# A change to a kernel

A Trainium2 kernel in Tile. Each change is traced through the code before it is run; then its result is given, and at the end why.

## The inputs

From the reference program:

~~~python
D_MODEL = 1024
BATCH = 1
SEQ = 256
DEPTH = 2
N_HEADS = 16
HEAD_DIM = D_MODEL // N_HEADS
Q_BLOCK = 128
MOBA_BLOCK = 256
MOBA_TOPK = 3
N_BUCKETS = 32
MAX_DISTANCE = 128
D_FF = 2816
N_EXPERTS = 8
TOP_K = 2
D_FF_EXPERT = 3584
N_DENSE = (DEPTH + 1) // 2
N_MOE = DEPTH // 2
RMS_EPS = 1e-6
NEG_BIG = -1e30
kernel_name = 'hybrid_stickbreak_moba_moe_block'
_drawn_inputs = setup_inputs
def setup_inputs(seed: int = 0) -> dict:
    key = jax.random.key(seed)
    ks = jax.random.split(key, 14)
    nrm = lambda k, shape, fan_in: jax.random.normal(k, shape, jnp.float32) * fan_in ** -0.5
    x = jax.random.normal(ks[0], (BATCH, SEQ, D_MODEL), jnp.float32)
    w_qkv = nrm(ks[1], (DEPTH, D_MODEL, 3 * D_MODEL), D_MODEL)
    w_o = nrm(ks[2], (DEPTH, D_MODEL, D_MODEL), D_MODEL)
    mixer_norm = 1.0 + 0.02 * jax.random.normal(ks[3], (DEPTH, D_MODEL), jnp.float32)
    ffn_norm = 1.0 + 0.02 * jax.random.normal(ks[4], (DEPTH, D_MODEL), jnp.float32)
    rel_bias = 0.5 * jax.random.normal(ks[5], (N_BUCKETS, N_HEADS), jnp.float32)
    w1 = nrm(ks[6], (N_DENSE, D_MODEL, D_FF), D_MODEL)
    w3 = nrm(ks[7], (N_DENSE, D_MODEL, D_FF), D_MODEL)
    w2 = nrm(ks[8], (N_DENSE, D_FF, D_MODEL), D_FF)
    router = nrm(ks[9], (N_MOE, D_MODEL, N_EXPERTS), D_MODEL)
    e_w1 = nrm(ks[10], (N_MOE, N_EXPERTS, D_MODEL, D_FF_EXPERT), D_MODEL)
    e_w3 = nrm(ks[11], (N_MOE, N_EXPERTS, D_MODEL, D_FF_EXPERT), D_MODEL)
    e_w2 = nrm(ks[12], (N_MOE, N_EXPERTS, D_FF_EXPERT, D_MODEL), D_FF_EXPERT)
    final_norm = 1.0 + 0.02 * jax.random.normal(ks[13], (D_MODEL,), jnp.float32)
    return {'x': x, 'w_qkv': w_qkv, 'w_o': w_o, 'mixer_norm': mixer_norm,
            'ffn_norm': ffn_norm, 'rel_bias': rel_bias, 'w1': w1, 'w3': w3, 'w2': w2,
            'router': router, 'e_w1': e_w1, 'e_w3': e_w3, 'e_w2': e_w2,
            'final_norm': final_norm}
def setup_inputs(seed=0):
    import zlib
    import numpy as np
    out = dict(_drawn_inputs(seed))
    spreads = {}
    factors = {}
    for name, (base, spread) in spreads.items():
        noise = np.random.default_rng([zlib.crc32(name.encode()), seed]).standard_normal(out[name].shape)
        drawn = base * np.exp(spread * noise) if base else spread * noise
        out[name] = __import__('jax').numpy.asarray(drawn.astype(out[name].dtype))
    for name, factor in factors.items():
        out[name] = (out[name] * factor).astype(out[name].dtype)
    return out
~~~

## The kernel

This version passes the check below. Parts that the changes do not touch are left out, as marked.

~~~python
import collections
import math
from contextlib import ExitStack
import concourse.bass as bass
import concourse.tile as tile
from concourse import mybir
from concourse.bass import ds
from concourse._compat import with_exitstack
F32 = mybir.dt.float32
F32R = mybir.dt.float32r
BF16 = mybir.dt.bfloat16
AF = mybir.ActivationFunctionType
ALU = mybir.AluOpType
PSUM = bass.MemoryType.PSUM
P = 128
D = 1024
S = 256
NB = S // P
NC = D // P
NH = 16
DH = 64
DFF = 2816
NE = 8
DFE = 3584
FC = 512
EPS = 1e-6
BIG = 1e30
N_BUCKETS = 32
MAX_DISTANCE = 128
RING = 9
RING1, RING2, RING3 = 1, 4, 3
GRAN = 2048
HALF = GRAN // 2
NV = 384
WARM = 6
WARMS = 1, 1, 1
MIDDLE = 6
PUMPS = (7, 7), (7, 7), (7, 7), (7, 7), (2, 3), (2, 3), (1, 3), (2, 2), (2, 2)
@with_exitstack
def block_kernel(ctx: ExitStack, tc: tile.TileContext, x, w_qkv, w_o, mixer_norm, ffn_norm,
                 rel_bias, w1, w3, w2, router, e_w1, e_w3, e_w2, final_norm, onehot, out):
    nc = tc.nc
    nc.scalar.preload_act_table_set("natural_log_exp_and_others")
    const = ctx.enter_context(tc.tile_pool(name="const", bufs=1))
    ring = ctx.enter_context(tc.tile_pool(name="ring", bufs=RING))
    split = ctx.enter_context(tc.tile_pool(name="split", bufs=4))
    act = ctx.enter_context(tc.tile_pool(name="act", bufs=1))
    small = ctx.enter_context(tc.tile_pool(name="small", bufs=2))
    psp = ctx.enter_context(tc.tile_pool(name="psp", bufs=1, space=PSUM))
    dramp = ctx.enter_context(tc.tile_pool(name="dramp", bufs=1, space=bass.MemoryType.DRAM))
    bank = [psp.tile([P, FC], F32, name=f"bank{i}") for i in range(8)]
    jobs = []
    def cols(w, f0, fn, nk=4):
        v = w.rearrange("(c p) f -> p c f", p=P)
        for c in range(0, NC, nk):
            jobs.append((v[:, c:c + nk, f0:f0 + fn], nk, fn))
    def rows(w, f0, fn):
        v = w[f0:f0 + fn].rearrange("(p j) d -> p j d", p=P)
        for j in range(0, fn // P, 2):
            jobs.append((v[:, j:j + 2], 2, D))
    def orows(w, r0, n=FC):
        v = w[r0:r0 + n].rearrange("(c p) d -> p c d", p=P)
        for j in range(0, n // P, 2):
            jobs.append((v[:, j:j + 2], 2, D))
    fcs = [(0, DFF % FC)] + [(f, FC) for f in range(DFF % FC, DFF, FC)]
    ecs = [(f, min(FC, DFE - f)) for f in range(0, DFE, FC)]
    for layer in range(2):
        for g in range(2):
            for part in range(3):
                cols(w_qkv[layer], part * D + g * FC, FC, 2 if (layer, g, part) == (0, 0, 0) else 4)
        for g in range(2):
            orows(w_o[layer], g * 512)
        if layer == 0:
            for i, (f0, fn) in enumerate(fcs):
                cols(w1[0], f0, fn, 4 if fn == FC else 8)
                cols(w3[0], f0, fn, 4 if fn == FC else 8)
                if i:
                    orows(w2[0], *fcs[i - 1])
            orows(w2[0], *fcs[-1])
    prev = None
    for e in range(NE):
        for f0, fn in ecs:
            cols(e_w1[0, e], f0, fn)
            cols(e_w3[0, e], f0, fn)
            if prev is not None:
                rows(e_w2[0, prev[0]], prev[1], prev[2])
            prev = (e, f0, fn)
# ... lines 88 to 91 left out
    def behind(*pairs):
        for a, b in pairs:
            if b is not None:
                tc.add_manual_dep(a.ins, b.ins.name,
                                  mybir.DependencyInfo(mybir.DependencyClass.NoSync,
                                                       mybir.DependencyReason.DATA),
                                  reason="issue order")
    held, recent = [None, None], [None]
    loaded, n_loaded, n_used = [], [0], [0]
    slots_of = collections.deque([ring] * RING)
    def more_ring(name, n, side=None):
        pool = tc.tile_pool(name=name, bufs=n, side=side, reuse_waits="tile")
        slots_of.extendleft([ctx.enter_context(pool)] * n)
        load_ahead()
    def load_next():
        src, nk, fn = jobs[n_loaded[0]]
        pool = slots_of.popleft()
        slots_of.append(pool)
        t = pool.tile([P, GRAN], F32, name="raw")
        nc.sync.dma_start(t[:, :nk * fn].rearrange("p (c f) -> p c f", f=fn), src)
        loaded.append(t)
        n_loaded[0] += 1
    def load_ahead():
        while n_loaded[0] < min(n_used[0] + len(slots_of), len(jobs)):
            load_next()
    def stream(n, g=None, hold=(None, None), free=2):
        got = taken = 0
        while got < n:
            load_ahead()
            t = loaded[n_used[0]]
            _, nk, fn = jobs[n_used[0]]
            n_used[0] += 1
            k = min(nk, HALF // fn)
            for c0 in range(0, nk, k):
                wh = split.tile([P, HALF], F32R, name="wh")
                wl = split.tile([P, HALF], F32R, name="wl")
                m = k * fn
                src = t[:, c0 * fn:c0 * fn + m]
                if g is None:
                    i0 = nc.scalar.activation(wh[:, :m], src, AF.Copy)
                    i1 = nc.vector.tensor_sub(wl[:, :m], src, wh[:, :m].bitcast(F32))
                    if taken >= free:
                        behind((i0, hold[0]), (i1, hold[1]))
                else:
                    for c in range(k):
                        cs = slice(c * fn, (c + 1) * fn)
                        gc = gcol[:, g, got + c0 + c:got + c0 + c + 1]
                        i0 = nc.scalar.activation(wh[:, cs], src[:, cs], AF.Copy, scale=gc)
                        i1 = nc.vector.scalar_tensor_tensor(
                            wl[:, cs], src[:, cs], gc, wh[:, cs].bitcast(F32), op0=ALU.mult,
                            op1=ALU.subtract)
                        if taken >= free:
                            behind((i0, hold[0]), (i1, hold[1]))
                recent[0] = i0
                taken += 1
                for c in range(k):
                    yield wh[:, c * fn:(c + 1) * fn], wl[:, c * fn:(c + 1) * fn]
            got += nk
        assert got == n
    def mm3(ps, s, m, start, stop):
        i0 = nc.tensor.matmul(ps, s[0], m[0], start=start, stop=False)
        nc.tensor.matmul(ps, s[0], m[1], start=False, stop=False)
        i1 = nc.tensor.matmul(ps, s[1], m[0], start=False, stop=stop)
        return i0, i1
    def split_out(src, h, l):
        return (nc.scalar.activation(h, src, AF.Copy),
                nc.vector.tensor_sub(l, src, h.bitcast(F32)))
    ht = [act.tile([P, D], F32, name=f"h{b}") for b in range(NB)]
    op = ctx.enter_context(tc.tile_pool(name="op", bufs=1))
    oh_t, ol_t = (op.tile([P, NC, S], F32R, name=n, bufs=1) for n in ("oh_t", "ol_t"))
    xpool = ExitStack()
    xp = xpool.enter_context(tc.tile_pool(name="xp", bufs=1, side="right"))
    layer0 = ExitStack()
    op0 = layer0.enter_context(tc.tile_pool(name="op0", bufs=2))
    grow = op0.tile([4 * NC, P], F32, name="grow", bufs=1)
    nc.scalar.dma_start(grow[:2 * NC], mixer_norm.rearrange("l (c p) -> (l c) p", p=P))
    nc.scalar.dma_start(grow[2 * NC:], ffn_norm.rearrange("l (c p) -> (l c) p", p=P))
    for b in range(NB):
        for hs in (slice(0, FC), slice(FC, D)):
            nc.sync.dma_start(ht[b][:, hs], x[0, b * P:(b + 1) * P, hs])
        load_next()
    ones = const.tile([P, P], BF16, name="ones")
    nc.vector.memset(ones, 1.0)
    def warm(n, ps, after=None):
        i0 = after
        for _ in range(n):
            i0 = nc.tensor.matmul(ps, ones, ones.unsqueeze(1).to_broadcast([P, 4, P]),
                                  start=True, stop=True)
            behind((i0, after))
        return i0
    warm(WARM, bank[6])
    ident = const.tile([P, P], F32, name="ident")
    nc.gpsimd.memset(ident, 0.0)
    nc.gpsimd.affine_select(out=ident, in_=ident, compare_op=ALU.not_equal, fill=1.0, base=0,
                            pattern=[[-1, P]], channel_multiplier=1)
    warm(4, bank[6], nc.tensor.transpose(bank[7][:, :4 * NC], grow, ident[:4 * NC, :4 * NC]))
    gcol = const.tile([P, 4, NC], F32, name="gcol")
    nc.vector.tensor_copy(gcol.rearrange("p n c -> p (n c)"), bank[7][:, :4 * NC])
    mhalf = const.tile([P, 1], F32, name="mhalf")
    nc.gpsimd.memset(mhalf, -0.5)
    stri = const.tile([P, P], BF16, name="stri")
    nc.gpsimd.memset(stri, 1.0)
    nc.gpsimd.affine_select(out=stri, in_=stri, compare_op=ALU.is_gt, fill=0.0, base=0,
                            pattern=[[1, P]], channel_multiplier=-1)
    iota = const.tile([P, P], BF16, name="iota")
    nc.gpsimd.iota(iota, pattern=[[1, P]], base=1, channel_multiplier=0,
                   allow_small_or_imprecise_dtypes=True)
    before = const.tile([P, NE, NE], BF16, name="before")
    nc.gpsimd.memset(before, 1.0)
    nc.gpsimd.affine_select(out=before, in_=before, compare_op=ALU.is_gt, fill=0.0, base=0,
                            pattern=[[1, NE], [-1, NE]], channel_multiplier=0)
    rv_d = dramp.tile([NH, P, NV], F32, name="rv_d")
    rb = op0.tile([N_BUCKETS, NH], F32, name="rb", bufs=1)
    nc.gpsimd.dma_start(rb, rel_bias)
    oh = op0.tile([N_BUCKETS, S], F32, name="oh", bufs=1)
    nc.gpsimd.dma_start(oh, onehot)
    rv = op0.tile([NH, NV], F32, name="rv", bufs=1)
    nc.gpsimd.memset(rv[:, S:], BIG)
    def bias_rows():
        nc.tensor.matmul(bank[7][:NH, :S], rb, oh, start=True, stop=True)
        nc.vector.tensor_scalar(rv[:, :S], bank[7][:NH, :S], -1.0, None, op0=ALU.mult)
    def bias_tile(pool, h0, n):
        t = pool.tile([P, n, S], F32, name="bias")
        src = bass.AP(tensor=rv_d.tensor, offset=rv_d.offset + h0 * P * NV + P - 1,
                      ap=[[NV - 1, P], [P * NV, n], [1, S]])
        nc.gpsimd.dma_start(t, src)
        return t
    hn = [act.tile([P, D], F32, name=f"hn{b}") for b in range(NB)]
    x_h = xp.tile([P, NB, NC, P], F32R, name="x_h")
    x_l = xp.tile([P, NB, NC, P], F32R, name="x_l")
    xh, xl = ([t[:, b] for b in range(NB)] for t in (x_h, x_l))
    rms = [[const.tile([P, 1], F32, name=f"rms{n}{b}") for b in range(NB)] for n in range(4)]
    def rnorm(b, n):
        ss = small.tile([P, 1], F32, name="ss")
        tmp = sp[1][:, :D] if n == 3 else hn[b]
        i0 = nc.scalar.activation(tmp, ht[b], AF.Square, accum_out=ss)
        ms = small.tile([P, 1], F32, name="ms")
        nc.vector.tensor_scalar(ms, ss, 1.0 / D, EPS, op0=ALU.mult, op1=ALU.add)
        nc.gpsimd.tensor_tensor(rms[n][b], ms, mhalf, op=ALU.pow)
        return i0
    turned_last = [None]
    def turn(b, i):
        ps = bank[3 + 2 * b + i]
        for c in range(4):
            turned_last[0] = nc.tensor.transpose(ps[:, c * P:(c + 1) * P],
                                ht[b][:, (4 * i + c) * P:(4 * i + c + 1) * P], ident)
        return ps
    def norm_t(b, n, rms_too=True):
        for i in range(2):
            i0, i1 = split_out(turn(b, i),
                               xh[b][:, 4 * i:4 * i + 4].rearrange("p c t -> p (c t)"),
                               xl[b][:, 4 * i:4 * i + 4].rearrange("p c t -> p (c t)"))
        if rms_too:
            behind((rnorm(b, n), i0))
        return i0, i1
    def xs(b, c):
        return xh[b][:, c], xl[b][:, c]
    def rms_row(pool, n, ps):
        for b in range(NB):
            nc.tensor.matmul(ps[:, b * P:(b + 1) * P], rms[n][b].to_broadcast([P, P]), ident,
                             start=b == 0, stop=b == NB - 1, skip_group_check=True)
        t = pool.tile([P, S], F32, name="rms_row", bufs=1)
        nc.scalar.activation(t, ps[:, :S], AF.Copy)
        return t
    def turned(ps, c, w):
        for m in range(4):
            to = ps[m // 2].rearrange("p (m b t) -> p m b t", b=NB, t=P)[:, m % 2]
            ms = slice(m * P, (m + 1) * P)
            for i, (a, z) in enumerate(((0, x_h), (0, x_l), (1, x_h))):
                nc.tensor.matmul(to, w[a][:, ms], z[:, :, c], start=c + i + m % 2 == 0,
                                 stop=c == NC - 1 and m % 2 == 1 and i == 2,
                                 skip_group_check=True)
            if m % 2:
                yield
    def attention(layer, hold, bias, early, late, mid, then):
        first, pools = ExitStack(), ExitStack()
        gp = first.enter_context(tc.tile_pool(name=f"gp{layer}", bufs=1, side="right"))
        wp = pools.enter_context(tc.tile_pool(name=f"wp{layer}", bufs=2))
        rs = rms[layer]
        qs = -0.125 if layer else 0.125
        acc = [[bank[0], bank[1]], [bank[2], bank[7]]]
        qT, kT, vv = {}, {}, {}
        if not layer:
            identb = wp.tile([P, P], BF16, name="identb", bufs=1)
            nc.vector.tensor_copy(identb, ident)
            maskb = wp.tile([P, P], BF16, name="maskb", bufs=1)
# ... lines 278 to 280 left out
            tri = wp.tile([P, P], F32, name="tri", bufs=1)
# ... lines 282 to 284 left out
            ntri = wp.tile([P, P], F32R, name="ntri", bufs=1)
            nc.vector.tensor_copy(ntri, tri)
            nones = wp.tile([P, P], F32R, name="nones", bufs=1)
            nc.vector.tensor_scalar(nones, ones, -1.0, None, op0=ALU.mult)
        def project(g, part, banks=(0, 1)):
            if part == 2:
                t = (wp if g else gp).tile([P, NB, FC], F32, name="v", bufs=1)
                vv[g] = t
            else:
                t = (wp if g else gp).tile([P, 4, S], F32, name="qT" if part == 0 else "kT", bufs=1)
# ... lines 295 to 322 left out
            nat = [wp.tile([P, FC], F32, name="nat") for _ in range(NB)]
# ... lines 324 to 333 left out
        def next_bank(p=0):
            rot[0] += 1
            if layer:
                return bank[(3, 4, 5)[rot[0] % 3]]
            if p < 6:
                return bank[(3, 4, 5, 7)[(rot[0] - 1) % 4]]
            return bank[(3, 4, 5, 3)[(rot[0] - 1) % 4]]
        halves = (0, DH)
        def values(p, ws):
            g, pr = divmod(p, 4)
            ops = bank[6]
            for kb in range(2):
                for o, wT in zip(halves, ws):
                    j0 = pr * P + o
                    nc.tensor.matmul(ops[o:o + DH, kb * P:S], vv[g][:, kb, j0:j0 + DH],
                                     wT[:, kb * S:kb * P + S], start=kb == 0, stop=kb == 1)
            split_out(ops[:, :S], oh_t[:, p], ol_t[:, p])
        def stick(p):
# ... lines 352 to 366 left out
            for z in zs:
                t = wp.tile([P, 3 * P], F32, name="t", bufs=3)
# ... lines 369 to 372 left out
                sh = wp.tile([P, 3 * P], F32R, name="sh", bufs=3)
                sl = wp.tile([P, 3 * P], F32R, name="sl", bufs=3)
# ... lines 375 to 379 left out
            for z, part in zip(zs, parts):
# ... lines 381 to 384 left out
                wT = wp.tile([P, 3 * P], F32, name="wT", bufs=3)
# ... lines 386 to 389 left out
        def soft(p):
# ... lines 391 to 402 left out
            for m, z in enumerate(zs):
                s = wp.tile([P, 3 * P], F32, name="t", bufs=4)
                mn = small.tile([P, 2], F32, name="mn", bufs=4)
                sm = small.tile([P, 2], F32, name="sm", bufs=4)
                rs = small.tile([P, 2], F32, name="rsm", bufs=4)
# ... lines 408 to 419 left out
            for s in ss:
# ... lines 421 to 423 left out
                wT = wp.tile([P, 3 * P], F32, name="wT", bufs=3)
# ... lines 425 to 428 left out
        def w_out(g):
            def part(b, i, w):
                pr = g * 4 + i
                first = None
                for half in range(2):
                    i0, i1 = mm3(acc[b][half],
                        (oh_t[:, pr, b * P:(b + 1) * P], ol_t[:, pr, b * P:(b + 1) * P]),
                        tuple(a[:, half * FC:(half + 1) * FC] for a in w), pr == 0, pr == NC - 1)
                    first = first or i0
                return first, i1
# ... lines 439 to 461 left out
        def chain(*gens):
            for x in gens:
                yield from x()
# ... lines 465 to 474 left out
        def pump(f, n):
            for _ in range(n):
                next(f, None)
# ... lines 478 to 504 left out
    def gate_mul(t, p1, p3, n, rs=None):
        if rs is None:
            nc.scalar.activation(t[:, :n], p1[:, :n], AF.Silu)
            nc.vector.tensor_mul(t[:, :n], t[:, :n], p3[:, :n])
        else:
            nc.scalar.activation(t[:, :n], p1[:, :n], AF.Silu, scale=rs)
            nc.vector.scalar_tensor_tensor(t[:, :n], p3[:, :n], rs, t[:, :n], op0=ALU.mult,
                                           op1=ALU.mult)
        return t
    def hid_t(t, n, ps, a, c, apart=True):
        k = n // P
        tv = t[:, :n].rearrange("p (f j) -> p j f" if apart else "p (j f) -> p j f", j=k)
        for j in range(k):
            nc.tensor.transpose(ps[:, j * P:(j + 1) * P], tv[:, j], ident)
        split_out(ps[:, :n], a[:, :n], c[:, :n])
        return [(a[:, j * P:(j + 1) * P], c[:, j * P:(j + 1) * P]) for j in range(k)]
    def down(ps, hT, j, w, start, stop):
        for half in range(2):
            mm3(ps[half], hT[j], tuple(a[:, half * FC:(half + 1) * FC] for a in w),
                start and j == 0, stop and j == len(hT) - 1)
    def dense_ffn(pool, hold, then):
        y = [[bank[0], bank[1]], [bank[2], bank[7]]]
        pend = None
        last = len(fcs) - 1
        for i, (f0, n) in enumerate(fcs):
            if i == 0:
                for k in range(2):
                    ws = list(stream(NC, 2, hold[0]) if k == 0 else stream(NC, 2, hold[1], 0))
                    for b in range(NB):
                        for c, w in enumerate(ws):
                            mm3(bank[3 + k + 2 * b][:, :n], xs(b, c), w, c == 0, c == NC - 1)
                row = rms_row(pool, 2, bank[7])
                hid = [gate_mul(pool.tile([P, FC], F32, name="hid"), bank[3 + 2 * b],
                                bank[4 + 2 * b], n, rms[2][b]) for b in range(NB)]
                hT = [hid_t(hid[b], n, y[b][0], pool.tile([P, FC], F32R, name="hth"),
                            pool.tile([P, FC], F32R, name="htl"), False) for b in range(NB)]
            else:
                for k in range(2):
                    for c, w in enumerate(stream(NC, 2)):
                        for _ in turned((bank[3 + 2 * k], bank[4 + 2 * k]), c, w):
                            pass
                rows2 = row.unsqueeze(1).to_broadcast([P, 2, S])
                hT = [[], []]
                for m in range(2):
                    u = [pool.tile([P, FC], F32, name="hid") for _ in range(2)]
                    for k in range(2):
                        nc.vector.tensor_mul(u[k].rearrange("p (m t) -> p m t", t=S),
                                             bank[3 + 2 * k + m].rearrange("p (m t) -> p m t", t=S),
                                             rows2)
                    nc.scalar.activation(u[0], u[0], AF.Silu)
                    nc.vector.tensor_mul(u[1], u[1], u[0])
                    a, z = (pool.tile([P, FC], F32R, name=name) for name in ("hth", "htl"))
                    split_out(u[1], a, z)
                    for j in range(2):
                        for b in range(NB):
                            ts = slice(j * S + b * P, j * S + (b + 1) * P)
                            hT[b].append((a[:, ts], z[:, ts]))
            if pend is not None:
                for j, w in enumerate(stream(len(pend[0]))):
                    for b in range(NB):
                        down(y[b], pend[b], j, w, i == 1, False)
            pend = hT
        ws = list(stream(len(pend[0])))
        for b in range(NB):
            for j, w in enumerate(ws):
                down(y[b], pend[b], j, w, False, True)
            for half in range(2):
                hs = slice(half * FC, (half + 1) * FC)
                nc.vector.tensor_add(ht[b][:, hs], ht[b][:, hs], y[b][half])
            then(b)
    hold = [norm_t(b, 0, False) for b in range(NB)]
    sp = [t.rearrange("p c t -> p (c t)") for t in (oh_t, ol_t)]
    attention(0, hold, None, bias_rows, lambda: None, lambda: None,
              lambda b: hold.append(norm_t(b, 2)))
    hold = hold[2:]
    nc.gpsimd.dma_start(rv_d, rv.unsqueeze(1).to_broadcast([NH, P, NV]))
    layer0.close()
    with tc.tile_pool(name="fp", bufs=4) as fp:
        dense_ffn(fp, hold, lambda b: hold.append(norm_t(b, 1)))
    mp = ctx.enter_context(tc.tile_pool(name="mp", bufs=1))
    rt = mp.tile([P, NC, NE], F32, name="rt")
    nc.gpsimd.dma_start(rt, router[0].rearrange("(c p) e -> p c e", p=P))
    nc.vector.tensor_mul(rt, rt, gcol[:, 3].unsqueeze(2).to_broadcast([P, NC, NE]))
    lg = mp.tile([P, NB, NE], F32, name="lg")
    rank = mp.tile([P, NB, NE], F32, name="rank")
    sel = mp.tile([P, NB, NE], BF16, name="sel")
    slot = mp.tile([P, NB, NE], F32, name="slot")
    raws = [None, None, None]
    def logits(b, after, between=None):
        lps = bank[0][:, b * NE:(b + 1) * NE]
        for c in range(NC):
            if c == MIDDLE and between:
                i0 = between()
                behind((i0, after))
                after = i0
            i0 = nc.tensor.matmul(lps, hn[b][:, c * P:(c + 1) * P], rt[:, c], start=c == 0,
                                  stop=c == NC - 1)
            behind((i0, after))
            after = i0
        return i0, nc.vector.tensor_copy(lg[:, b], lps)
    def ranks(b):
        oth = lg[:, b].unsqueeze(1).to_broadcast([P, NE, NE])
        own = lg[:, b].unsqueeze(2).to_broadcast([P, NE, NE])
        gt = mp.tile([P, NE, NE], BF16, name="gt")
        eq = mp.tile([P, NE, NE], BF16, name="eq")
        nc.vector.tensor_tensor(eq, oth, own, op=ALU.is_equal)
        nc.vector.tensor_mul(eq, eq, before)
        nc.vector.tensor_tensor(gt, oth, own, op=ALU.is_gt)
        nc.vector.tensor_add(gt, gt, eq)
        nc.vector.tensor_reduce(rank[:, b], gt, axis=mybir.AxisListType.X, op=ALU.add)
        return nc.vector.tensor_scalar(sel[:, b], rank[:, b], 2.0, None, op0=ALU.is_lt)
    def numbers(b):
        pps = bank[5 + b][:, :NE]
        if b:
            nc.tensor.matmul(pps, ones, sel[:, 0], start=True, stop=False)
        i0 = nc.tensor.matmul(pps, stri, sel[:, b], start=b == 0, stop=True)
        nc.vector.scalar_tensor_tensor(slot[:, b], pps, 1.0, sel[:, b], op0=ALU.add,
                                       op1=ALU.mult)
        return i0
    def normed(b, half, dve):
        hs = slice(half * FC, (half + 1) * FC)
        if dve:
            return nc.vector.scalar_tensor_tensor(hn[b][:, hs], ht[b][:, hs], rms[3][b],
                                                  gains[half], op0=ALU.mult, op1=ALU.mult)
        i0 = nc.scalar.activation(hn[b][:, hs], ht[b][:, hs], AF.Copy, scale=rms[3][b])
        nc.gpsimd.tensor_mul(hn[b][:, hs], hn[b][:, hs], gains[half])
        return i0
    def route(b):
        for i in range(2):
            ps = turn(b, i)
            xt = hn[b][:, i * FC:(i + 1) * FC]
            if i and b:
                nc.vector.tensor_copy(xt, ps)
            else:
                i0 = nc.scalar.activation(xt, ps, AF.Copy)
        raws[b] = i0
        if not b:
            warm(WARMS[0], bank[1])
            return
        squares = [rnorm(0, 3), rnorm(1, 3)]
        behind((squares[0], raws[1]), (squares[1], squares[0]))
        i0, _ = logits(0, turned_last[0])
        i0 = warm(WARMS[1], bank[7], i0)
        r0 = ranks(0)
        behind((normed(0, 0, True), r0))
        i0, _ = logits(1, i0, lambda: numbers(0))
        i0 = warm(WARMS[2], bank[7], i0)
        i1 = normed(0, 1, False)
        behind((i1, squares[1]))
        i2 = normed(1, 0, False)
        behind((i2, i1))
        r1 = ranks(1)
        behind((normed(1, 1, True), r1))
        held[0] = i2
        raws[2] = i0
    gains, gain_pool = [], ExitStack()
    def load_gains():
        xpool.close()
        more_ring("ring3", RING3, "right")
        rows = gain_pool.enter_context(tc.tile_pool(name="gains", bufs=2, side="right"))
        for half in range(2):
            t = rows.tile([P, FC], F32, name="gain")
            src = ffn_norm[1, half * FC:(half + 1) * FC]
            nc.gpsimd.dma_start(t, src.partition_broadcast(P))
            gains.append(t)
    def bias(pool, p):
        return bias_tile(pool, 2 * p, 2)
    more_ring("ring1", RING1)
    attention(1, hold[2:], bias, lambda: None, load_gains, lambda: more_ring("ring2", RING2), route)
    gain_pool.close()
    ep = ctx.enter_context(tc.tile_pool(name="ep", bufs=1, side="right"))
    eh, el = (sp[0][:, i * D:(i + 1) * D].rearrange("p (c t) -> p c t", t=P) for i in range(2))
    hts = [sp[1][:, i * FC:(i + 1) * FC] for i in range(2)]
    ys = [ep.tile([P, FC], F32R, name="yh"), sp[1][:, D + 2 * S:]]
    pe, pt = (sp[1][:, D + i * S:D + (i + 1) * S].rearrange("p (b t) -> p b t", t=P)
              for i in range(2))
    top = mp.tile([P, 2, NB, NE], F32, name="top")
    tv = mp.tile([P, 2, NB], F32, name="tv")
    isk = mp.tile([P, 2, NB, NE], F32, name="isk")
    ex = mp.tile([P, 3, NB], F32, name="ex")
    gate = mp.tile([P, NB, NE], F32, name="gate")
    def gates():
        for i in range(2):
            behind((nc.vector.tensor_scalar(isk[:, i], rank, float(i), None, op0=ALU.is_equal),
                    held[1]))
            for b in range(NB):
                nc.vector.scalar_tensor_tensor(top[:, i, b], lg[:, b], rms[3][b], isk[:, i, b],
                                               op0=ALU.mult, op1=ALU.mult)
            nc.vector.tensor_reduce(tv[:, i], top[:, i], axis=mybir.AxisListType.X, op=ALU.add)
        nc.vector.tensor_sub(ex[:, 0], tv[:, 1], tv[:, 0])
        nc.scalar.activation(ex[:, 0], ex[:, 0], AF.Exp)
        nc.vector.tensor_scalar(ex[:, 1], ex[:, 0], 1.0, None, op0=ALU.add)
        nc.vector.reciprocal(ex[:, 1], ex[:, 1])
        nc.vector.tensor_mul(ex[:, 2], ex[:, 0], ex[:, 1])
        for b in range(NB):
            nc.vector.tensor_scalar(gate[:, b], isk[:, 0, b], ex[:, 1, b:b + 1], None,
                                    op0=ALU.mult)
            nc.vector.scalar_tensor_tensor(gate[:, b], isk[:, 1, b], ex[:, 2, b:b + 1],
                                           gate[:, b], op0=ALU.mult, op1=ALU.add)
    def gather(e, banks, later):
        def mark(b):
            return nc.vector.tensor_scalar(pe[:, b], iota, slot[:, b, e:e + 1], None,
                                           op0=ALU.is_equal)
        def part(b, i, later):
            ps = bank[banks[i]]
            for c in range(4):
                cc = 4 * i + c
                i0 = nc.tensor.matmul(ps[:, c * P:(c + 1) * P], hn[b][:, cc * P:(cc + 1) * P],
                                      pe[:, b].bitcast(F32), start=b == 0 and c == 0,
                                      stop=b == NB - 1 and c == 3, skip_group_check=True)
                behind((i0, later))
        def done(i):
            split_out(bank[banks[i]], eh[:, 4 * i:4 * i + 4].rearrange("p c t -> p (c t)"),
                      el[:, 4 * i:4 * i + 4].rearrange("p c t -> p (c t)"))
        mark(0)
        if e == 0:
            part(0, 0, later)
            later = numbers(1)
            part(0, 1, later)
            held[1] = mark(1)
            for i in range(2):
                part(1, i, later)
                done(i)
        else:
            mark(1)
            for i in range(2):
                for b in range(NB):
                    part(b, i, later)
                done(i)
    def slots(e):
        ps = bank[2]
        gs = small.tile([P, 1], F32, name="gs")
        for b in range(NB):
            nc.tensor.transpose(ps[:, b * P:(b + 1) * P], pe[:, b].bitcast(F32), ident)
        for b in range(NB):
            nc.tensor.matmul(ps[:, S:S + 1], pe[:, b].bitcast(F32), gate[:, b, e:e + 1],
                             start=b == 0, stop=b == NB - 1, skip_group_check=True)
        nc.scalar.activation(pt.rearrange("p b t -> p (b t)"), ps[:, :S], AF.Copy)
        nc.scalar.activation(gs, ps[:, S:S + 1], AF.Copy)
        return gs
    y = [bank[0], bank[1]]
    def split_y(half, gs, out):
        yh, yl = out
        nc.scalar.activation(yh, y[half], AF.Copy, scale=gs)
        nc.vector.scalar_tensor_tensor(yl, y[half], gs, yh.bitcast(F32), op0=ALU.mult,
                                       op1=ALU.subtract)
        return yh, yl
    def scatter(gs, halves=(0, 1), out=ys):
        n = 0
        for half in halves:
            hs = slice(half * FC, (half + 1) * FC)
            yh, yl = split_y(half, gs, out)
            for b in range(NB):
                ps = bank[7] if n % 2 else bank[2]
                n += 1
                nc.tensor.matmul(ps, pt[:, b], yl, start=True, stop=False)
                i0 = nc.tensor.matmul(ps, pt[:, b], yh, start=False, stop=True)
                i1 = nc.vector.tensor_add(ht[b][:, hs], ht[b][:, hs], ps)
        return i0, i1
    pend, done = None, None
    gather(0, (3, 4), raws[2])
    k = 0
    most_v = None
    pos2 = mp.tile([P, NB, NE], F32, name="pos2")
    for e in range(NE):
        for i, (f0, n) in enumerate(ecs):
            b1, b3 = (5, 6) if k % 2 == 0 else (3, 4)
            k += 1
            for bk in (b1, b3):
                if bk == b3:
                    held[:] = None, None
                for c, w in enumerate(stream(NC, hold=held)):
                    _, last = mm3(bank[bk], (eh[:, c], el[:, c]), w, c == 0, c == NC - 1)
                if pend is not None and bk == b1:
                    hT = hid_t(pend[1], FC, bank[pend[2]], *hts)
            if i == len(ecs) - 1 and e + 1 < NE:
                gather(e + 1, (2, 7), last)
            t = gate_mul(ep.tile([P, FC], F32, name="nat"), bank[b1], bank[b3], n)
            if pend is not None:
                for j, w in enumerate(stream(4)):
                    down(y, hT, j, w, pend[0] == 0, pend[0] == len(ecs) - 1)
            pend = (i, t, b1)
            if i == 0:
                if done is not None:
                    scatter(done)
                else:
                    gates()
                    cps = bank[2]
                    for b in range(NB):
                        nc.tensor.matmul(cps[:, :NE], ones, sel[:, b], start=b == 0,
                                         stop=b == NB - 1)
                    most = mp.tile([P, 1], F32, name="most")
                    nc.vector.tensor_reduce(most, cps[:, :NE], axis=mybir.AxisListType.X,
                                            op=ALU.max)
                    most_i = mp.tile([P, 1], mybir.dt.int32, name="most_i")
                    nc.vector.tensor_copy(most_i, most)
                    nc.vector.tensor_scalar(pos2, slot, -float(P), None, op0=ALU.add)
                done = slots(e)
    hT = hid_t(pend[1], FC, bank[pend[2]], *(sp[0][:, i * FC:(i + 1) * FC] for i in range(2)))
    row = ep.tile([P, FC], F32, name="nat")
    one = sp[0][:, D:D + P]
    nc.gpsimd.tensor_scalar(one, ident, 0.0, 1.0, op0=ALU.mult, op1=ALU.add)
    one = one.bitcast(F32)
    for half in range(2):
        nc.sync.dma_start(row[32 * half:32 * half + 1],
                          final_norm[half * FC:(half + 1) * FC].unsqueeze(0))
    most_v = nc.values_load(most_i[0:1, 0:1], min_val=0, max_val=S)
    def rest(e):
        gs = small.tile([P, 1], F32, name="gs")
        scr = ring.tile([P, GRAN], F32, name="raw")
        scr2 = ring.tile([P, GRAN], F32, name="raw")
        pe = scr2[:, D + S:D + 2 * S].rearrange("p (b t) -> p b t", t=P)
        xe = scr2[:, :D].rearrange("p (c t) -> p c t", t=P)
        pt = scr2[:, D:D + S].rearrange("p (b t) -> p b t", t=P)
        for b in range(NB):
            nc.vector.tensor_scalar(pe[:, b], iota, pos2[:, b, ds(e, 1)], None, op0=ALU.is_equal)
        for b in range(NB):
            nc.tensor.transpose(bank[2][:, b * P:(b + 1) * P], pe[:, b], ident)
        nc.vector.tensor_copy(pt.rearrange("p b t -> p (b t)"), bank[2][:, :S])
        ge = small.tile([P, NB], F32, name="ge")
        nc.vector.tensor_copy(ge, gate[:, :, ds(e, 1)].rearrange("p b o -> p (b o)"))
        for b in range(NB):
            nc.tensor.matmul(bank[7][:, :1], pe[:, b], ge[:, b:b + 1], start=b == 0,
                             stop=b == NB - 1)
        nc.vector.tensor_copy(gs, bank[7][:, :1])
        for i in range(2):
            for c in range(4):
                cc = 4 * i + c
                for b in range(NB):
                    nc.tensor.matmul(bank[3 + i][:, c * P:(c + 1) * P],
                                     hn[b][:, cc * P:(cc + 1) * P], pe[:, b],
                                     start=b == 0 and c == 0, stop=b == NB - 1 and c == 3,
                                     skip_group_check=True)
            nc.vector.tensor_copy(xe[:, 4 * i:4 * i + 4].rearrange("p c t -> p (c t)"),
                                  bank[3 + i])
        for i, (f0, n) in enumerate(ecs):
            for w, ps in ((e_w1, bank[3]), (e_w3, bank[4])):
                wv = w[0][ds(e, 1)].rearrange("o (c p) f -> p (o c) f", p=P)
                for c in range(0, NC, 4):
                    t = ring.tile([P, GRAN], F32, name="raw")
                    tv = t.rearrange("p (c f) -> p c f", f=n)
                    nc.sync.dma_start(tv, wv[:, c:c + 4, f0:f0 + n])
                    for k in range(4):
                        nc.tensor.matmul(ps, xe[:, c + k], tv[:, k], start=c + k == 0,
                                         stop=c + k == NC - 1)
            hid = gate_mul(scr[:, D + FC:], bank[3], bank[4], n)
            hT = scr[:, D:D + FC]
            hv = hid.rearrange("p (f j) -> p j f", j=4)
            for j in range(4):
                nc.tensor.transpose(bank[2][:, j * P:(j + 1) * P], hv[:, j], ident)
            nc.vector.tensor_copy(hT, bank[2])
            wv = e_w2[0][ds(e, 1), f0:f0 + n].rearrange("o (p j) d -> p (o j) d", p=P)
            for j in range(0, 4, 2):
                t = ring.tile([P, GRAN], F32, name="raw")
                tv = t.rearrange("p (c f) -> p c f", f=D)
                nc.sync.dma_start(tv, wv[:, j:j + 2])
                for k in range(2):
                    for half in range(2):
                        nc.tensor.matmul(bank[5 + half], hT[:, (j + k) * P:(j + k + 1) * P],
                                         tv[:, k, half * FC:(half + 1) * FC],
                                         start=i == 0 and j + k == 0,
                                         stop=i == len(ecs) - 1 and j + k == 3)
        yf = scr[:, :D]
        for half in range(2):
            hs = slice(half * FC, (half + 1) * FC)
            nc.vector.tensor_scalar(yf[:, hs], bank[5 + half], gs, None, op0=ALU.mult)
            for b in range(NB):
                nc.tensor.matmul(bank[3 + b], pt[:, b], yf[:, hs], start=True, stop=True)
# ... lines 873 to 876 left out
    ss = small.tile([P, NB, 2], F32, name="ss2")
# ... lines 878 to 887 left out
    for b in range(NB):
        behind((nc.vector.tensor_mul(ht[b][:, :FC], ht[b][:, :FC], bank[3]), i1))
        ms = small.tile([P, 1], F32, name="ms")
# ... lines 891 to 893 left out
        rs = small.tile([P, 1], F32, name="rs")
# ... lines 895 to 900 left out
_INS = ['x', 'w_qkv', 'w_o', 'mixer_norm', 'ffn_norm', 'rel_bias', 'w1', 'w3', 'w2', 'router',
        'e_w1', 'e_w3', 'e_w2', 'final_norm']
_OUTS = [((1, S, D), 'float32')]
def _bucket_onehot():
    import numpy as np
    dist = np.arange(S - 1, -1, -1)
    exact = N_BUCKETS // 2
    nf = np.maximum(dist, 1).astype(np.float32)
    large = exact + (np.log(nf / np.float32(exact)) / np.float32(math.log(MAX_DISTANCE / exact))
                     * np.float32(N_BUCKETS - exact)).astype(np.int32)
    bucket = np.where(dist < exact, dist, np.minimum(large, N_BUCKETS - 1))
    return (np.arange(N_BUCKETS)[:, None] == bucket[None, :]).astype(np.float32)
def kernel(**inputs):
# ... lines 914 to 921 left out
    for name, a in given:
        arrays[f"in_{name}_dram"] = a
        args.append(nc.dram_tensor(f"in_{name}_dram", a.shape, _mybir.dt.from_np(a.dtype), kind="ExternalInput").ap())
    for i, (shape, dtype) in enumerate(_OUTS):
        dt = _mybir.dt.from_np(_np.dtype(dtype))
        args.append(nc.dram_tensor(f"out_{i}_dram", shape, dt, kind="ExternalOutput").ap())
# ... lines 928 to 933 left out
~~~

## The check

Each version is built for the chip and then run in the instruction-level simulator with its race detector on. The run must end, and the outputs must be finite and agree with the reference within bounds. A version can fail by a data race, a semaphore race, a deadlock, NaN or inf, wrong values, a read of memory that it has not written, or a refusal by the build. The simulator fills memory that was never written with NaN and refuses most reads of bytes that still belong to an earlier tile. Tile gives a tile its slot at its first write; tiles of one tag take their slots in the order in which the code first writes them, while other ready work may be reordered; a deadlock over slots is found when the kernel is built. The race detector takes semaphore waits and drains, with what follows from them, as order. Queue order serves between TensorE's matmuls and transposes, except in the row-tile case below; on another engine it does not order a compute instruction's write after an earlier compute instruction's read, whatever the distance. It also counts as data races, when nothing orders them, two engines on one PSUM bank and 32-partition quadrant, reads included; two matmuls from different row tiles of one tiling mode into one bank and quadrant; and two Pool instructions in which different Q7 cores both read or both write the same 16 partitions, the cores being counted from each operand's start partition. A wait on an engine's compute instruction covers its earlier compute instructions. Most reads of SBUF or PSUM bytes last written under another tensor's name are refused, padding included.

## Change 1, to the kernel above

~~~diff
--- before.py
+++ after.py
@@ -28,13 +28,14 @@
 N_BUCKETS = 32
 MAX_DISTANCE = 128
 RING = 9
-RING1, RING2, RING3 = 1, 4, 3
+RING1, RING2, RING3 = 1, 3, 3
 GRAN = 2048
 HALF = GRAN // 2
 NV = 384
 WARM = 6
 WARMS = 1, 1, 1
 MIDDLE = 6
+FAR = 4096
 PUMPS = (7, 7), (7, 7), (7, 7), (7, 7), (2, 3), (2, 3), (1, 3), (2, 2), (2, 2)
 @with_exitstack
 def block_kernel(ctx: ExitStack, tc: tile.TileContext, x, w_qkv, w_o, mixer_norm, ffn_norm,
@@ -201,6 +202,8 @@
     nc.gpsimd.affine_select(out=before, in_=before, compare_op=ALU.is_gt, fill=0.0, base=0,
                             pattern=[[1, NE], [-1, NE]], channel_multiplier=0)
     rv_d = dramp.tile([NH, P, NV], F32, name="rv_d")
+    xs_d = dramp.tile([NE * P, D], F32, name="xs_d")
+    ys_d = dramp.tile([(NE - 1) * P, D], F32, name="ys_d")
     rb = op0.tile([N_BUCKETS, NH], F32, name="rb", bufs=1)
     nc.gpsimd.dma_start(rb, rel_bias)
     oh = op0.tile([N_BUCKETS, S], F32, name="oh", bufs=1)
@@ -579,6 +582,9 @@
     hold = hold[2:]
     nc.gpsimd.dma_start(rv_d, rv.unsqueeze(1).to_broadcast([NH, P, NV]))
     layer0.close()
+    nc.gpsimd.memset(hn[1], 0.0)
+    nc.gpsimd.dma_start(xs_d.rearrange("(e p) d -> p e d", p=P),
+                        hn[1].unsqueeze(1).to_broadcast([P, NE, D]))
     with tc.tile_pool(name="fp", bufs=4) as fp:
         dense_ffn(fp, hold, lambda b: hold.append(norm_t(b, 1)))
     mp = ctx.enter_context(tc.tile_pool(name="mp", bufs=1))
@@ -701,10 +707,55 @@
                                     op0=ALU.mult)
             nc.vector.scalar_tensor_tensor(gate[:, b], isk[:, 1, b], ex[:, 2, b:b + 1],
                                            gate[:, b], op0=ALU.mult, op1=ALU.add)
-    def gather(e, banks, later):
-        def mark(b):
-            return nc.vector.tensor_scalar(pe[:, b], iota, slot[:, b, e:e + 1], None,
-                                           op0=ALU.is_equal)
+    place = mp.tile([P, NB, NE], F32, name="pos2")
+    row_in = mp.tile([P, 2, NB], mybir.dt.uint32, name="row_in")
+    def send():
+        nc.gpsimd.iota(rank, pattern=[[0, NB], [P, NE]], base=-1, channel_multiplier=0,
+                       allow_small_or_imprecise_dtypes=True)
+        nc.vector.tensor_scalar(place, slot, float(P), float(FAR), op0=ALU.is_gt, op1=ALU.mult)
+        nc.vector.tensor_add(place, place, slot)
+        nc.vector.tensor_add(place, place, rank)
+        nc.vector.tensor_mul(top, isk, place.unsqueeze(1).to_broadcast([P, 2, NB, NE]))
+        nc.vector.tensor_reduce(tv, top, axis=mybir.AxisListType.X, op=ALU.add)
+        nc.vector.tensor_copy(row_in, tv)
+        for b in range(NB):
+            for k in range(2):
+                nc.gpsimd.indirect_dma_start(
+                    xs_d, bass.IndirectOffsetOnAxis(ap=row_in[:, k, b:b + 1], axis=0), hn[b],
+                    None, bounds_check=NE * P - 1, oob_is_err=False)
+    def fetch(b, k):
+        t = ep.tile([P, D], F32, name="xr" if k == 0 else "yr")
+        nc.gpsimd.memset(t, 0.0)
+        nc.gpsimd.indirect_dma_start(
+            t, None, ys_d, bass.IndirectOffsetOnAxis(ap=row_in[:, k, b:b + 1], axis=0),
+            bounds_check=(NE - 1) * P - 1, oob_is_err=False)
+        return t
+    def add_rows(b, ts):
+        for k, t in enumerate(ts):
+            nc.vector.scalar_tensor_tensor(ht[b], t, ex[:, 1 + k, b:b + 1], ht[b], op0=ALU.mult,
+                                           op1=ALU.add)
+    def load_x(e):
+        t = ep.tile([P, D], F32, name="xr")
+        nc.gpsimd.dma_start(t, xs_d[e * P:(e + 1) * P])
+        return t
+    def store_y(e):
+        t = ep.tile([P, D], F32, name="yr")
+        nc.scalar.activation(t[:, :FC], y[0], AF.Copy)
+        nc.vector.tensor_copy(t[:, FC:], y[1])
+        nc.gpsimd.dma_start(ys_d[e * P:(e + 1) * P], t)
+    def mark(e, b):
+        return nc.vector.tensor_scalar(pe[:, b], iota, slot[:, b, e:e + 1], None, op0=ALU.is_equal)
+    def take(i, bk):
+        split_out(bank[bk], eh[:, 4 * i:4 * i + 4].rearrange("p c t -> p (c t)"),
+                  el[:, 4 * i:4 * i + 4].rearrange("p c t -> p (c t)"))
+    def turn_x(t, banks, later):
+        for i in range(2):
+            for c in range(4):
+                cc = 4 * i + c
+                behind((nc.tensor.transpose(bank[banks[i]][:, c * P:(c + 1) * P],
+                                            t[:, cc * P:(cc + 1) * P], ident), later))
+            take(i, banks[i])
+    def gather(banks, later):
         def part(b, i, later):
             ps = bank[banks[i]]
             for c in range(4):
@@ -713,24 +764,14 @@
                                       pe[:, b].bitcast(F32), start=b == 0 and c == 0,
                                       stop=b == NB - 1 and c == 3, skip_group_check=True)
                 behind((i0, later))
-        def done(i):
-            split_out(bank[banks[i]], eh[:, 4 * i:4 * i + 4].rearrange("p c t -> p (c t)"),
-                      el[:, 4 * i:4 * i + 4].rearrange("p c t -> p (c t)"))
-        mark(0)
-        if e == 0:
-            part(0, 0, later)
-            later = numbers(1)
-            part(0, 1, later)
-            held[1] = mark(1)
-            for i in range(2):
-                part(1, i, later)
-                done(i)
-        else:
-            mark(1)
-            for i in range(2):
-                for b in range(NB):
-                    part(b, i, later)
-                done(i)
+        mark(0, 0)
+        part(0, 0, later)
+        later = numbers(1)
+        part(0, 1, later)
+        held[1] = mark(0, 1)
+        for i in range(2):
+            part(1, i, later)
+            take(i, banks[i])
     def slots(e):
         ps = bank[2]
         gs = small.tile([P, 1], F32, name="gs")
@@ -762,10 +803,10 @@
                 i1 = nc.vector.tensor_add(ht[b][:, hs], ht[b][:, hs], ps)
         return i0, i1
     pend, done = None, None
-    gather(0, (3, 4), raws[2])
+    gather((3, 4), raws[2])
     k = 0
     most_v = None
-    pos2 = mp.tile([P, NB, NE], F32, name="pos2")
+    pos2 = place
     for e in range(NE):
         for i, (f0, n) in enumerate(ecs):
             b1, b3 = (5, 6) if k % 2 == 0 else (3, 4)
@@ -778,17 +819,18 @@
                 if pend is not None and bk == b1:
                     hT = hid_t(pend[1], FC, bank[pend[2]], *hts)
             if i == len(ecs) - 1 and e + 1 < NE:
-                gather(e + 1, (2, 7), last)
+                turn_x(xr, (2, 7), last)
             t = gate_mul(ep.tile([P, FC], F32, name="nat"), bank[b1], bank[b3], n)
             if pend is not None:
                 for j, w in enumerate(stream(4)):
                     down(y, hT, j, w, pend[0] == 0, pend[0] == len(ecs) - 1)
             pend = (i, t, b1)
             if i == 0:
-                if done is not None:
-                    scatter(done)
+                if e:
+                    store_y(e - 1)
                 else:
                     gates()
+                    send()
                     cps = bank[2]
                     for b in range(NB):
                         nc.tensor.matmul(cps[:, :NE], ones, sel[:, b], start=b == 0,
@@ -799,7 +841,20 @@
                     most_i = mp.tile([P, 1], mybir.dt.int32, name="most_i")
                     nc.vector.tensor_copy(most_i, most)
                     nc.vector.tensor_scalar(pos2, slot, -float(P), None, op0=ALU.add)
-                done = slots(e)
+            if i == 1 and e + 1 < NE:
+                xr = load_x(e + 1)
+            if e == NE - 1:
+                if i == 0:
+                    for b in range(NB):
+                        mark(e, b)
+                    done = slots(e)
+                elif i == 2:
+                    came = fetch(0, 0), fetch(0, 1)
+                elif i == 3:
+                    add_rows(0, came)
+                    came = fetch(1, 0), fetch(1, 1)
+                elif i == 4:
+                    add_rows(1, came)
     hT = hid_t(pend[1], FC, bank[pend[2]], *(sp[0][:, i * FC:(i + 1) * FC] for i in range(2)))
     row = ep.tile([P, FC], F32, name="nat")
     one = sp[0][:, D:D + P]
~~~

### Trace

**1. Hunks in order.**
- Constants: RING2 goes 4→3; FAR=4096 is new.
- DRAM tiles: `xs_d` [1024,1024] and `ys_d` [896,1024] are added in `dramp`.
- After `layer0.close()`: `hn[1]` is zeroed on Pool and broadcast by DMA into `xs_d`.
- New helpers: `place` (tag pos2, in mp), `row_in` uint32 [P,2,NB], `send`, `fetch`, `add_rows`, `load_x`, `store_y`, `mark`, `take`, `turn_x`. Tags `xr` and `yr` appear in `ep`, which has bufs=1.
- `gather` keeps only expert 0. `pos2 = place`.
- Expert loop: `turn_x` on banks 2 and 7; `store_y` replaces the per-expert `scatter`; `send` follows `gates`; `load_x` comes at i=1; at e=7 there are marks and slots at i=0, then fetches and adds at i=2..4.

**2. Space.** `ep` grows by xr 4096 + yr 4096 = 8192 B per partition. One ring slot is GRAN·4 = 8192 B, and one is dropped. `row_in` adds 16 B, padded to 32 B. The last phase in bytes:
- rings 9+1+3+3 = 16 slots: 131072
- split 8·4096: 32768
- oh_t and ol_t: 16384
- ht and hn: 16384
- ep 2048+2048+8192: 12288
- const about 1824, small about 768, mp about 1280

The sum is 212768, against about 208 KiB. It is tight, but only 32 B above the old version. Places hidden in left-out lines cannot be added; the visible sum fits.

**3. Zero fill.** `nc.gpsimd.memset(hn[1], 0.0)` follows attention 0, whose callback's `rnorm(1,2)` writes hn[1] as scratch. Tile orders the two writers. The DMA `xs_d.rearrange("(e p) d -> p e d")` takes its partitions from dim 0 on the SBUF side, and the source repeats with step 0, which the Trainium skill allows for a source. The next writer of hn[1] is `rnorm(1,1)` or a later `route` write; either must wait on the DMA's read through Tile's tracking. All 8·128 rows become zero.

**4. Row numbers.** slot = (earlier count + 1)·sel, so it is 1-based. `iota(rank, pattern=[[0,NB],[P,NE]], base=-1)` gives 128e−1. For slot 1 and e=0 the row is 0; for slot 128 and e=0, 127; for slot 1 and e=7, 896. With slot 129 the `is_gt` gives 1·4096, so the row is at least 4224 and beyond 1023. Could a −1 reach the uint32? A non-selected place holds slot 0, but `isk` multiplies it by 0. Ranks are distinct because `eq` is masked by `before`, and rank 0 and 1 both have sel=1, so the sum holds exactly one nonnegative row. All values are integers under 2^24, so the fp32 ALU is exact.

**5. Overwriting rank, top and tv.** Are they still needed? `gates()` is called before `send()`. It reads rank into isk, and top and tv into ex, before the overwrites. The Pool iota's write after DVE reads is a cross-engine dependency that Tile signals. After that `rest` reads pos2 and gate. `slot[:,1]` comes from `numbers(1)` in the gather before the loop. `pos2` reuses place only after `tensor_mul(top, isk, place...)`, and DVE write-after-read is tracked on the same tile.

**6. Operand legality.** `top` is [P,2,16] in effect; place broadcasts as [0,2],[1,16], three free dims at most. The reduce writes [P,2,NB] in fp32. Iota, memset and the new DMAs touch SBUF or DRAM only; Pool never sees PSUM. `store_y` reads bank 0 on ACT and bank 1 on DVE, each with one PSUM input.

**7. Scatter to xs_d.** There are four indirect DMAs, `hn[b]` to rows `row_in[:, k, b:b+1]`. By then hn holds the normalised token rows that gather reads. Are destination rows unique? Within one DMA, two tokens of the same expert have different slots, and different experts have different 128-row ranges; out-of-range rows are dropped by `bounds_check=NE * P - 1, oob_is_err=False`. The zero fill and the scatters all write `xs_d`, and the Trainium skill says that queue order does not order DMAs, so order needs the completion semaphore. Tile sees the full `xs_d` as the output operand and makes those waits.

**8. load_x / turn_x.** e=0, i=1: `xr = load_x(1)` reads rows 128..255 after the scatters. At i=6 `turn_x(xr, (2,7), last)` transposes into banks 2 and 7. Bank 2 had cps, read out by the reduce at i=0; bank 7 is otherwise idle. A middle trip e=3 loads rows 512..639 at i=1. The last load is e=6, rows 896..1023. The `take` writes of eh and el come after the e-trip's mm3 reads, since i=6 is the last chunk and both stream loops have been emitted. The NoSync edge points to an earlier TensorE instruction, so no cycle. Unfilled rows are zero, which matches the one-hot gather.

**9. store_y.** At e=1, i=0, pend[0]=6, so `down(..., stop)` ends expert 0 before `store_y(0)`. The next y start is at i=1, and it must wait for both bank readers. Trips 1..7 store rows of experts 0..6, filling all 896 rows of `ys_d`. Expert 7 stays for the tail.

**10. Slots of xr and yr.** With one slot each, xr is written by loads 1..7, then fetch(0,0), fetch(1,0); yr by stores 0..6, then fetch(0,1), fetch(1,1). Does a later writer wait for something behind it? Load e+1's xr was read by turn_x at i=6 of trip e, before load e+2. At e=7, fetch(0,·) at i=2 waits for turn_x(7) and store 6. `add_rows(0, came)` comes before `fetch(1,·)` in code order. No circular wait.

**11. fetch.** `memset(t, 0.0)` precedes the gather, so rows beyond 895 (expert 7 or overflow) give zero rather than the slot's old bytes. All in-range rows were stored in step 9. The memset and gather both write t, and Tile orders them. ex[:,1] is the gate of rank 0 and ex[:,2] of rank 1, matching `1 + k`. ht is updated in place element by element with the same pattern on one engine.

**12. Expert 7.** `mark(7,b)` rewrites pe under the same tile ol_t, and `slots(e)` reads it into pt and gs. Previously the marks were in gather; now they come directly before slots, in the same trip. The final scatter lies in the left-out tail (lines 873 to 887 region), so it is not judged; `done`, `ys` and `scatter` keep their meaning. Overflow still goes through `rest` with pos2, and is not double-counted because FAR drops it from xs_d and from the fetch.

**13. Pool neighbours.** The new iota and memsets all start at partition 0 over 128 partitions, so each Q7 core keeps its own 16; no cross-core overlap arises.

**14. Weighing.** No fault follows from the printed lines. The riskiest new access is the fetch of `ys_d` by row numbers, closed by the memset before it together with `bounds_check=(NE - 1) * P - 1` and the seven stores. Remaining doubts are the thin SBUF margin and the builder's tracking of indirect DMAs on DRAM tiles. The forecast is a pass.

Verdict before the run: it passes the check (chance of passing: 77 in 100).

### Result

The version passed the check. It also gave the right result on a Trainium2 chip.

## Why change 1 passed

A near version was refused by the build:

~~~text
ValueError: Not enough space for pool "ep" with 12 kb per partition, max_allocated=0 in MemoryType.SB. There was 11.90625 kb per partition left
  Pool allocated at kernel.py:681
  line 989, in kernel: block_kernel(tc, *args)
~~~

From that version to this one:

~~~diff
--- before.py
+++ after.py
@@ -204,5 +204,5 @@
     rv_d = dramp.tile([NH, P, NV], F32, name="rv_d")
     xs_d = dramp.tile([NE * P, D], F32, name="xs_d")
-    ys_d = dramp.tile([NE * P, D], F32, name="ys_d")
+    ys_d = dramp.tile([(NE - 1) * P, D], F32, name="ys_d")
     rb = op0.tile([N_BUCKETS, NH], F32, name="rb", bufs=1)
     nc.gpsimd.dma_start(rb, rel_bias)
@@ -708,20 +708,15 @@
             nc.vector.scalar_tensor_tensor(gate[:, b], isk[:, 1, b], ex[:, 2, b:b + 1],
                                            gate[:, b], op0=ALU.mult, op1=ALU.add)
-    eoff = mp.tile([P, NE], F32, name="eoff")
-    nc.gpsimd.iota(eoff, pattern=[[P, NE]], base=-1, channel_multiplier=0,
-                   allow_small_or_imprecise_dtypes=True)
-    place = mp.tile([P, NB, NE], F32, name="place")
-    rowf = mp.tile([P, 2, NB], F32, name="rowf")
+    place = mp.tile([P, NB, NE], F32, name="pos2")
     row_in = mp.tile([P, 2, NB], mybir.dt.uint32, name="row_in")
-    row_out = mp.tile([P, 2, NB], mybir.dt.uint32, name="row_out")
     def send():
+        nc.gpsimd.iota(rank, pattern=[[0, NB], [P, NE]], base=-1, channel_multiplier=0,
+                       allow_small_or_imprecise_dtypes=True)
         nc.vector.tensor_scalar(place, slot, float(P), float(FAR), op0=ALU.is_gt, op1=ALU.mult)
         nc.vector.tensor_add(place, place, slot)
-        nc.vector.tensor_add(place, place, eoff.unsqueeze(1).to_broadcast([P, NB, NE]))
+        nc.vector.tensor_add(place, place, rank)
         nc.vector.tensor_mul(top, isk, place.unsqueeze(1).to_broadcast([P, 2, NB, NE]))
-        nc.vector.tensor_reduce(rowf, top, axis=mybir.AxisListType.X, op=ALU.add)
-        nc.vector.tensor_copy(row_in, rowf)
-        nc.vector.scalar_tensor_tensor(row_out, isk[:, :, :, NE - 1], float(FAR), rowf,
-                                       op0=ALU.mult, op1=ALU.add)
+        nc.vector.tensor_reduce(tv, top, axis=mybir.AxisListType.X, op=ALU.add)
+        nc.vector.tensor_copy(row_in, tv)
         for b in range(NB):
             for k in range(2):
@@ -733,6 +728,6 @@
         nc.gpsimd.memset(t, 0.0)
         nc.gpsimd.indirect_dma_start(
-            t, None, ys_d, bass.IndirectOffsetOnAxis(ap=row_out[:, k, b:b + 1], axis=0),
-            bounds_check=NE * P - 1, oob_is_err=False)
+            t, None, ys_d, bass.IndirectOffsetOnAxis(ap=row_in[:, k, b:b + 1], axis=0),
+            bounds_check=(NE - 1) * P - 1, oob_is_err=False)
         return t
     def add_rows(b, ts):
@@ -812,5 +807,5 @@
     k = 0
     most_v = None
-    pos2 = mp.tile([P, NB, NE], F32, name="pos2")
+    pos2 = place
     for e in range(NE):
         for i, (f0, n) in enumerate(ecs):
~~~

Space in SBUF was the likeliest break. `ep` holds `yh` and `nat` at 2048 B each and `xr` and `yr` at 4096 B each: 12288 B, the 12 kb in the message. The near version had 11.90625 kb left, 12192 B, so it was 96 B short. Both of those kb figures come from the message.

The differing lines return the bytes from `mp`, which is allocated before `ep`. `eoff` (32 B) goes because `iota(rank, ...)` reuses `rank`. `rowf` goes because the reduce writes `tv`. `row_out` goes, and `pos2 = place` makes one 64 B tile of two. Unpadded that is 32+16+16+64 = 128 B; with small tiles padded to 32 B, 160 B. Either exceeds 96, leaving 32 or 64 B over.

The reuse is sound: `gates()` reads `rank` and uses `tv` before `send()` overwrites them, and `send()` uses `place` before `pos2` is written into it. Dropping `row_out` goes with the seven-expert `ys_d` and `bounds_check=(NE - 1) * P - 1`: rows 896 and up, expert 7's and the overflow's, are skipped, and `memset(t, 0.0)` leaves zeros there.

The trace in hindsight. Step 2 decided it, with step 5 showing the overwritten tiles were finished with. The printed sizes do sum to 212768 B, just under about 208 KiB; the message implies a margin of 32 or 64 B. Step 14 ranked the `ys_d` fetch above the space, but named the thin margin as a doubt. The pass settles that doubt, and that the simulator accepts the order around the indirect DMAs, which step 7 assumed of Tile; the chip run gave the right result. Step 12 left the final scatter unjudged because its lines are not printed.

To carry over. When a change trades a ring slot for equally large tiles in a nearly full SBUF, add up the small new tiles in bytes too, and for each tile reused to save them check that its last old reader is issued before the overwrite.
